# Two-layer trunk: gated linear attention mixer, dense FFN, top-two expert routing

A Trainium2 kernel in Tile, and a series of changes to it. Each change is traced through the code, then its result is given.

The kernel runs two layers over 256 rows held as two 128-row blocks: a mixer in each layer, a dense FFN in the first and eight routed experts in the second. Each matmul against streamed weights is done as three F32R matmuls on high and low parts (`mm3`), and a `Stream` loads weights by DMA into rotating `wt` slots and converts them ahead of use. Generator tasks advanced by `tick` interleave attention, gating, normalisation and routing with the matmul loops. Short-lived tiles rotate through tags such as `s2`, `s1`, `ch` and `cl`, and PSUM results through the four `psy` and four `psw` banks. Tile derives every semaphore and, when all slots of a tag are held, makes a tile wait until one has been released by the last use of an earlier tile.

## The inputs

The reference program's inputs, by name, type and shape:

~~~text
x: float32 [1, 256, 1024]
w_in: float32 [2, 1024, 2576]
gm_ws: float32 [2, 4, 128, 128]
gm_bs: float32 [2, 4, 128]
gm_ln_g: float32 [2, 512]
gm_ln_b: float32 [2, 512]
gla_wa2: float32 [2, 16, 256]
gla_ba: float32 [2, 256]
gla_norm_g: float32 [2, 512]
w_out: float32 [2, 1024, 1024]
ln_mix_g: float32 [2, 1024]
ln_mix_b: float32 [2, 1024]
ffn_w_gate: float32 [1, 1024, 2816]
ffn_w_up: float32 [1, 1024, 2816]
ffn_w_down: float32 [1, 2816, 1024]
router_w: float32 [1, 1024, 8]
exp_w_gate: float32 [1, 8, 1024, 3584]
exp_w_up: float32 [1, 8, 1024, 3584]
exp_w_down: float32 [1, 8, 3584, 1024]
ln_ffn_g: float32 [2, 1024]
ln_ffn_b: float32 [2, 1024]
~~~

## The kernel

This version passes the check below. Parts that the changes do not touch are left out, as marked.

~~~python
from contextlib import ExitStack
import concourse.bass as bass
import concourse.tile as tile
from concourse import mybir
from concourse.masks import make_identity
from concourse._compat import with_exitstack
F32 = mybir.dt.float32
F32R = mybir.dt.float32r
I32 = mybir.dt.int32
AF = mybir.ActivationFunctionType
ALU = mybir.AluOpType
AX = mybir.AxisListType
P = 128
D = 1024
KT = D // P
DEPTH = 2
H = 4
FF = 2816
FE = 3584
NE = 8
ALPHA = float((2 * DEPTH) ** 0.25)
LN_EPS = 1e-5
RMS_EPS = 1e-6
TAU = 16.0
NS = 15
NR = 6
NC = 3
NQ = 5
LEAD = 18
LEAD_E = 8
@with_exitstack
def trunk(ctx: ExitStack, tc: tile.TileContext, x, w_in, gm_ws, gm_bs, gm_ln_g, gm_ln_b, gla_wa2, gla_ba,
          gla_norm_g, w_out, ln_mix_g, ln_mix_b, ffn_g, ffn_u, ffn_d, router_w, exp_g, exp_u, exp_d,
          ln_ffn_g, ln_ffn_b, out):
    nc = tc.nc
    x = x[0]
    out = out[0]
    const = ctx.enter_context(tc.tile_pool(name="const", bufs=1))
    wt = ctx.enter_context(tc.tile_pool(name="wt", bufs=1))
    act = ctx.enter_context(tc.tile_pool(name="act", bufs=2))
    ps_y = ctx.enter_context(tc.tile_pool(name="psy", bufs=4, space=bass.MemoryType.PSUM))
    ps_w = ctx.enter_context(tc.tile_pool(name="psw", bufs=4, space=bass.MemoryType.PSUM))
    def f4(name, dt=F32, shape=(P, D)):
        return act.tile(list(shape), dt, tag="f4", name=name, bufs=2)
    def s2(name, dt=F32, shape=(P, 512)):
        return act.tile(list(shape), dt, tag="s2", name=name, bufs=13)
    def s1(name, dt=F32, shape=(P, 256)):
        return act.tile(list(shape), dt, tag="s1", name=name, bufs=8)
    def tiny(name, n, dt=F32):
        return act.tile([P, n], dt, tag="tiny", name=name, bufs=16, padded_shape=[P, 32])
    def psy(name, shape=(P, 512), dt=F32):
        return ps_y.tile(list(shape), dt, tag="y", name=name)
    def psw(name, shape=(P, 512), dt=F32):
        return ps_w.tile(list(shape), dt, tag="w", name=name)
    ctx.enter_context(tc.manual_schedule())
    xf = [f4(f"xin{tb}") for tb in range(2)]
    nc.sync.dma_start(xf[0], x[0:P, :])
    warm = const.tile([P, 1], F32, name="warm")
    nc.vector.memset(warm, 0.0)
    nc.scalar.activation(warm, warm, AF.Gelu)
    ident = const.tile([P, P], F32, name="ident")
    make_identity(nc, ident)
    tri = const.tile([P, P], F32, name="tri")
    nc.gpsimd.memset(tri, 1.0 / TAU)
    nc.gpsimd.affine_select(tri, tri, pattern=[[1, P]], compare_op=ALU.is_ge, fill=0.0, base=0,
                            channel_multiplier=-1)
    nc.gpsimd.memset(tri[0:64, 64:128], 0.0)
    suf = const.tile([P, P], F32, name="suf")
    nc.gpsimd.memset(suf, 1.0 / TAU)
    nc.gpsimd.affine_select(suf, suf, pattern=[[-1, P]], compare_op=ALU.is_ge, fill=0.0, base=-1,
                            channel_multiplier=1)
    nc.gpsimd.memset(suf[64:128, 0:64], 0.0)
    cmask = const.tile([P, 2], F32, name="cmask")
    nc.gpsimd.memset(cmask, 0.0)
    nc.gpsimd.memset(cmask[0:64, 0:1], 1.0)
    nc.gpsimd.memset(cmask[64:128, 1:2], 1.0)
    tri_r = const.tile([P, P], F32R, name="tri_r")
    nc.vector.tensor_copy(tri_r, tri)
    suf_r = const.tile([P, P], F32R, name="suf_r")
    nc.vector.tensor_copy(suf_r, suf)
    cind_r = const.tile([P, 2], F32R, name="cind_r")
    nc.vector.tensor_scalar(cind_r, cmask, 1.0 / TAU, None, op0=ALU.mult)
    mask_i = tri.bitcast(I32)
    mhalf = const.tile([P, 4], F32, name="mhalf")
    nc.gpsimd.memset(mhalf, -0.5)
    qbd = []
    scT = []
    for tb in range(2):
        t = const.tile([P, 2, 2, P], F32, name=f"qbd{tb}")
        nc.gpsimd.memset(t, 0.0)
        qbd.append(t)
        t = const.tile([P, H, P], F32, name=f"scT{tb}")
        nc.gpsimd.memset(t, 0.0)
        scT.append(t)
    idle = list(range(NS))
    class Stream:
        def __init__(self):
            self.plan, self.index, self.parts, self.raw, self.held = [], {}, {}, {}, {}
            self.loaded = self.split = self.freed = 0
            self.hold = False
            self.now = self.at = 0
            self.lead, self.reserve = LEAD, NR
        def add(self, key, src, a, b, pieces=1, ticks=4):
            self.index[key] = len(self.plan)
            self.plan.append((src, a, b, pieces, self.at))
            self.at += ticks
        def cols(self, key, w, c0, n, pieces=(1, 1), ticks=None):
            v = w[:, c0:c0 + n].rearrange("(k p) n -> p k n", p=P)
            kk = 2048 // n
            for u in range(KT // kk):
                self.add((*key, u), v[:, u * kk:u * kk + kk, :], kk, n, pieces[u], ticks or kk)
        def rows(self, key, w, r0, ticks=4):
            self.add(key, w[r0:r0 + 256, :].rearrange("(k p) n -> p k n", p=P), 2, D, 1, ticks)
        def slot(self, name, dt, a, b):
            n = idle.pop(0)
            t = wt.tile([P, 2048], dt, tag=f"w{n}", name=name)
            return t[:, 0:a * b].rearrange("p (a b) -> p a b", a=a), n
        def load(self):
            i = self.loaded
            src, a, b, pieces, _ = self.plan[i]
            self.raw[i] = r, _ = self.slot(f"r{i}", F32, a, b)
            n = a // pieces
            for q in range(0, a, n):
                nc.sync.dma_start(r[:, q:q + n, :], src[:, q:q + n, :])
            self.loaded += 1
        def convert(self):
            for _ in self.converting():
                pass
        def converting(self):
            i = self.split
            src, a, b, pieces, _ = self.plan[i]
            if i == self.loaded:
                self.load()
            r, slot = self.raw.pop(i)
            h, sh = self.slot(f"h{i}", F32R, a, b)
            l, sl = self.slot(f"l{i}", F32R, a, b)
# ... lines 137 to 156 left out
        def get(self, key):
            i = self.index[key]
            while self.split <= i:
                self.convert()
            return self.parts[i]
        def free(self, key):
            assert self.index[key] == self.freed, (key, self.index[key], self.freed)
            self.parts.pop(self.freed)
            idle.extend(self.held.pop(self.freed))
            self.freed += 1
    W = Stream()
    class Task:
        def __init__(self, gen):
            self.gen, self.wait, self.over = gen, 0, False
            side.append(self)
            self.step()
        def step(self):
            try:
                self.wait = next(self.gen)
            except StopIteration:
                self.over = True
        def finish(self):
            while not self.over:
                self.step()
    side = []
    def tick(n=1):
        for _ in range(n):
            for t in list(side):
                if not t.over:
                    t.wait -= 1
                    if t.wait <= 0:
                        t.step()
            side[:] = [t for t in side if not t.over]
            W.now += 1
            W.pump(0 if W.hold else 100)
    def mm3(ps, xh, xl, wh, wl, start, stop):
        nc.tensor.matmul(ps, xh, wh, start=start, stop=False)
        nc.tensor.matmul(ps, xh, wl, start=False, stop=False)
        nc.tensor.matmul(ps, xl, wh, start=False, stop=stop)
    def split(dst_h, dst_l, src):
        nc.scalar.activation(dst_h, src, AF.Copy)
        nc.vector.tensor_tensor(dst_l, src, dst_h.bitcast(F32), op=ALU.subtract)
    def bcast(v, n):
        return v.rearrange("(o n) -> o n", o=1).broadcast_to([P, n])
    def load_gb(g, b, nm):
        r = []
        for v, n in ((g, "g"), (b, "b")):
            r.append([])
            for hf in range(2):
                t = s2(f"{n}{nm}{hf}")
                nc.gpsimd.dma_start(t, bcast(v[hf * 512:hf * 512 + 512], 512))
                r[-1].append(t)
        return r
    def rsqrt(dst, src, eps, n):
        nc.vector.tensor_scalar(dst, src, eps, None, op0=ALU.add)
        nc.gpsimd.tensor_tensor(dst, dst, mhalf[:, 0:n], op=ALU.pow)
# ... lines 213 to 221 left out
    def to_T(tb, nm, xT):
        xh = act.tile([P, KT, P], F32R, tag="xh", name=f"xh{nm}{tb}")
        xl = act.tile([P, KT, P], F32R, tag="xl", name=f"xl{nm}{tb}")
        xT[tb] = xh, xl
        for hf in range(2):
# ... lines 227 to 231 left out
            if hf == 0:
                yield 2
    def ln_T(py, tb, gb, nm, xT, lag, release):
        W.hold = True
        st = tiny(f"st{nm}{tb}", 12)
# ... lines 237 to 245 left out
        if release:
            W.hold = False
            W.pump()
    def boundary(mm, py, gb, nm, xT, release=True):
        W.lead = 100
        mm(0)
        W.lead = LEAD
        t0 = Task(ln_T(py, 0, gb, nm, xT, 8, False))
        mm(1)
        t0.finish()
        return Task(ln_T(py, 1, gb, nm, xT, 10, release))
    def products(keys, xT, n, nm, done, ready=None, paired=False):
        if paired:
            for i, key in enumerate(keys):
                ps = [psw(f"{nm}{i}{tb}") for tb in range(2)]
                for u in range(2):
                    wh, wl = W.get((*key, u))
                    for tb in range(2):
                        xh, xl = xT[tb]
                        for j in range(4):
                            k = 4 * u + j
                            mm3(ps[tb], xh[:, k, :], xl[:, k, :], wh[:, j, :], wl[:, j, :], k == 0, k == KT - 1)
                            tick()
                        if u == 1:
                            done(i, tb, ps[tb])
                    W.free((*key, u))
            return
        for tb in range(2):
            if tb == 1 and ready is not None:
                ready.finish()
            for i, key in enumerate(keys):
                p = psw(f"{nm}{i}{tb}")
                kk = 2048 // n
                for u in range(KT // kk):
                    wh, wl = W.get((*key, u))
                    xh, xl = xT[tb]
                    for j in range(kk):
                        k = u * kk + j
                        mm3(p[:, 0:n], xh[:, k, :], xl[:, k, :], wh[:, j, :], wl[:, j, :], k == 0, k == KT - 1)
                        tick()
                    if tb == 1:
                        W.free((*key, u))
                done(i, tb, p)
    def transposed_parts(sg, nm, kt):
        tp = psw(f"th{nm}", (P, 4, P))
        for j in range(kt):
            nc.tensor.transpose(tp[:, j, :], sg[:, j * P:(j + 1) * P], ident)
        ch = act.tile([P, 4, P], F32R, tag="ch", name=f"ch{nm}", bufs=4)
        cl = act.tile([P, 4, P], F32R, tag="cl", name=f"cl{nm}", bufs=4)
        split(ch[:, 0:kt, :], cl[:, 0:kt, :], tp[:, 0:kt, :])
        return ch, cl
    def row_mm(py, key, ck, cl, first, last):
        wh, wl = W.get(key)
        for j in range(2):
            for hf in range(2):
                s = slice(hf * 512, hf * 512 + 512)
                mm3(py[hf], ck[:, j, :], cl[:, j, :], wh[:, j, s], wl[:, j, s], first and j == 0, last and j == 1)
            tick(2)
    wa_h, wa_l, wa2 = [], [], []
    stage = const.tile([P, P], F32, name="stage")
    nc.gpsimd.memset(stage, 0.0)
    cols = const.tile([P, H * DEPTH], F32, name="cols")
    def column_vectors():
        stp = psy("stp", (P, P))
        nc.tensor.transpose(stp, stage, ident)
        nc.vector.tensor_copy(cols, stp[:, 0:H * DEPTH])
    def bs_col(l, h):
        return cols[:, H * l + h:H * l + h + 1]
    def small_weights(l, queue, lag):
        t = s1(f"wa{l}", F32, (P, KT, 16))
        queue.dma_start(t, w_in[l, :, 2560:2576].rearrange("(k p) n -> p k n", p=P))
        t2 = const.tile([17, 256], F32, name=f"wa2_{l}")
        queue.dma_start(t2[0:16, :], gla_wa2[l])
        queue.dma_start(t2[16:17, :], gla_ba[l:l + 1, :])
        th = const.tile([P, KT, 16], F32R, name=f"wah{l}")
        tl = const.tile([P, KT, 16], F32R, name=f"wal{l}")
        yield lag
        split(th, tl, t)
        wa_h.append(th)
        wa_l.append(tl)
        wa2.append(t2)
    rw_h = const.tile([P, KT, NE], F32R, name="rw_h")
    rw_l = const.tile([P, KT, NE], F32R, name="rw_l")
    def router_weights():
        t = s1("rw", F32, (P, KT, NE))
        nc.gpsimd.dma_start(t, router_w[0].rearrange("(k p) n -> p k n", p=P))
        yield 40
        split(rw_h, rw_l, t)
    def mixer_plan(l):
        if l == 0:
            W.cols(("qk", l), w_in[l], 1024, 512, (4, 2), 8)
            W.cols(("v", l), w_in[l], 1536, 512, ticks=8)
        else:
            W.cols(("qk", l), w_in[l], 1024, 512)
            W.cols(("v", l), w_in[l], 1536, 512)
            W.at += 16
        W.cols(("gv", l), w_in[l], 512, 512)
        W.cols(("gu", l), w_in[l], 0, 512)
        W.at += 16
        W.cols(("og", l), w_in[l], 2048, 512)
        W.at += 8
        W.rows(("wo", l, 0), w_out[l], 0, 8)
        for u in range(1, 4):
            W.rows(("wo", l, u), w_out[l], u * 256)
        W.at += 12
# ... lines 351 to 362 left out
    def mixer(l, xT, small, ready, nxT):
# ... lines 364 to 368 left out
        def gated(i, tb, p):
            if i == 0:
                tasks["gv", tb] = Task(gated_v(tb, p))
            else:
                tasks["gu", tb] = Task(gated_u(tb, p))
# ... lines 374 to 421 left out
        def attend(i, tb, p):
            if i == 0:
                pqk[tb] = p
            else:
                vs[tb] = s2(f"v{l}{tb}")
                nc.scalar.activation(vs[tb], p, AF.Copy)
        def attention():
            yield 5 if l else 14
            z = psy(f"z{l}", (P, 2, 256))
            for tb in range(2):
                if tb == 1:
                    yield 6
                    if ready is not None:
                        ready.finish()
                xh, xl = xT[tb]
                pa = psy(f"pa{l}{tb}", (16, P))
                for k in range(KT):
                    mm3(pa, wa_h[l][:, k, :], wa_l[l][:, k, :], xh[:, k, :], xl[:, k, :], k == 0, k == KT - 1)
                aT = s1(f"aT{l}{tb}", F32, (17, P))
                nc.gpsimd.memset(aT, 1.0)
                nc.vector.tensor_copy(aT[0:16, :], pa)
                yield 5
                nc.tensor.matmul(z[:, tb, :], aT, wa2[l], start=True, stop=True)
            e = s2(f"e{l}", F32, (P, 2, 256))
            la = s2(f"la{l}", F32, (P, 2, 256))
            lh = s2(f"lh{l}", F32R, (P, 2, 256))
            ll = s2(f"ll{l}", F32R, (P, 2, 256))
            nc.scalar.activation(e, z, AF.Abs)
            nc.scalar.activation(e, e, AF.Exp, scale=-1.0)
            nc.scalar.activation(e, e, AF.Ln, bias=1.0)
            nc.vector.scalar_tensor_tensor(la, z, 0.0, e, op0=ALU.min, op1=ALU.subtract)
            split(lh, ll, la)
            yield 12
            pd = psy(f"pd{l}", (P, 2, 4))
            ebss, einvs = [], []
            for tb in range(2):
                pb = psy(f"pb{l}{tb}")
                for i, m in enumerate((tri_r, suf_r)):
                    o = pb[:, i * 256:i * 256 + 256]
                    nc.tensor.matmul(o, m, lh[:, tb, :], start=True, stop=False)
                    nc.tensor.matmul(o, m, ll[:, tb, :], start=False, stop=True)
                for p in range(2):
                    o = pd[:, tb, p * 2:p * 2 + 2]
                    nc.tensor.matmul(o, lh[:, tb, p * P:p * P + P], cind_r, start=True, stop=False)
                    nc.tensor.matmul(o, ll[:, tb, p * P:p * P + P], cind_r, start=False, stop=True)
                ebs = s2(f"ebs{l}{tb}")
                nc.scalar.activation(ebs, pb, AF.Exp)
                einv = s1(f"einv{l}{tb}")
                nc.scalar.activation(einv, pb[:, 0:256], AF.Exp, scale=-1.0)
                ebss.append(ebs)
                einvs.append(einv)
            dec = tiny(f"dec{l}", 8)
            nc.scalar.activation(dec, pd.rearrange("p a b -> p (a b)"), AF.Exp)
            yield 3
            qks, kdms, kTs = [], [], []
            for tb in range(2):
                ebs = ebss[tb]
                qk = s2(f"qkd{l}{tb}")
                nc.vector.scalar_tensor_tensor(qk[:, 0:256], pqk[tb][:, 0:256], 0.125, ebs[:, 0:256],
                                               op0=ALU.mult, op1=ALU.mult)
                nc.vector.tensor_tensor(qk[:, 256:512], pqk[tb][:, 256:512], einvs[tb], op=ALU.mult)
                kdm = s2(f"kdm{l}{tb}", F32, (P, 2, 256))
                for c in range(2):
                    if tb == 1 and c == 1:
                        continue
                    nc.vector.scalar_tensor_tensor(kdm[:, c, :], pqk[tb][:, 256:512], cmask[:, c:c + 1],
                                                   ebs[:, 256:512], op0=ALU.mult, op1=ALU.mult)
                qks.append(qk)
                kdms.append(kdm)
            for tb in range(2):
                yield 4
                pt = psy(f"qkT{l}{tb}")
                for j in range(4):
                    nc.tensor.transpose(pt[:, j * P:(j + 1) * P], qks[tb][:, j * P:(j + 1) * P], ident)
                kT = s1(f"kT{l}{tb}", F32, (P, 2, P))
                nc.scalar.activation(kT.rearrange("p a b -> p (a b)"), pt[:, 256:512], AF.Copy)
                for hh in range(2):
                    r = slice(64 * hh, 64 * hh + 64)
                    nc.scalar.activation(qbd[tb][r, :, hh, :], pt[r, 0:256].rearrange("p (a b) -> p a b", a=2),
                                         AF.Copy)
                kTs.append(kT)
            S = [None] * 4
            for c in range(3):
                tb = c // 2
                pk = psy(f"kv{l}{c}", (P, 2, 256))
                for p in range(2):
                    nc.tensor.matmul(pk[:, p, :], kdms[tb][:, c % 2, p * P:p * P + P],
# ... lines 509 to 521 left out
            for tb in range(2):
                psc = psy(f"sc{l}{tb}", (P, H, P))
                for p in range(2):
                    nc.tensor.matmul(psc[:, 2 * p:2 * p + 2, :], kTs[tb][:, p, :], qbd[tb][:, p, :, :],
                                     start=True, stop=True)
                nc.vector.copy_predicated(scT[tb], mask_i.unsqueeze(1).to_broadcast([P, H, P]), psc)
            for tb in range(2):
                yield 3
                po = psy(f"o{l}{tb}", (P, H, P))
                for h in range(H):
                    p, hh = divmod(h, 2)
                    for c in (2 * tb, 2 * tb + 1):
                        r = slice(64 * (c % 2), 64 * (c % 2) + 64)
                        nc.tensor.matmul(po[r, h, :], scT[tb][:, h, r], vs[tb][:, h * P:(h + 1) * P], start=True,
                                         stop=c == 0)
                        if c > 0:
                            nc.tensor.matmul(po[r, h, :], qbd[tb][:, p, hh, r], S[c][:, p, :], start=False, stop=True)
                sq = s2(f"sq{l}{tb}", F32, (P, H, P))
                nc.scalar.activation(sq, po, AF.Square)
                ms = tiny(f"ms{l}{tb}", 4)
                nc.vector.tensor_reduce(ms, sq, axis=AX.X, op=ALU.add)
                nc.vector.tensor_scalar(ms, ms, 1.0 / P, RMS_EPS, op0=ALU.mult, op1=ALU.add)
                nc.gpsimd.tensor_tensor(ms, ms, mhalf, op=ALU.pow)
                on = s2(f"on{l}{tb}", F32, (P, H, P))
                for h in range(H):
                    nc.vector.scalar_tensor_tensor(on[:, h, :], po[:, h, :], ms[:, h:h + 1],
                                                   ngb[:, h * P:(h + 1) * P], op0=ALU.mult, op1=ALU.mult)
                ons[tb] = on
        def out_gate(i, tb, p):
            tasks["og", tb] = Task(gate_o(tb, p))
        def gate_o(tb, p):
            sg = s2(f"sg{l}{tb}")
            nc.scalar.activation(sg, p, AF.Silu)
            tasks["att"].finish()
            nc.vector.tensor_tensor(sg, ons[tb].rearrange("p a b -> p (a b)"), sg, op=ALU.mult)
            yield 3
            cat[tb][1] = transposed_parts(sg, f"b{l}{tb}", 4)
        tasks["att"] = Task(attention())
        products([("qk", l), ("v", l)], xT, 512, f"qv{l}", attend, ready, l == 0)
        products([("gv", l), ("gu", l)], xT, 512, f"gm{l}", gated)
        products([("og", l)], xT, 512, f"og{l}", out_gate)
        gb = load_gb(ln_mix_g[l], ln_mix_b[l], f"mix{l}")
        py = [[psy(f"wo{l}{tb}{hf}") for hf in range(2)] for tb in range(2)]
        def out_mm(u, tb):
            tasks["gu", tb].finish()
            if u >= 2:
                tasks["og", tb].finish()
            ch, cl = cat[tb][u // 2]
            s = slice(2 * (u % 2), 2 * (u % 2) + 2)
            row_mm(py[tb], ("wo", l, u), ch[:, s, :], cl[:, s, :], u == 0, u == 3)
            if tb == 1:
                W.free(("wo", l, u))
        out_mm(0, 0)
        out_mm(0, 1)
        return boundary(lambda tb: [out_mm(u, tb) for u in (1, 2, 3)], py, gb, f"m{l}", nxT,
                        l + 1 < DEPTH)
    def hidden(pg, pu, nm, n):
        sg = s2(f"sg{nm}")
        nc.scalar.activation(sg[:, 0:n], pg[:, 0:n], AF.Silu)
        nc.vector.tensor_tensor(sg[:, 0:n], pu[:, 0:n], sg[:, 0:n], op=ALU.mult)
        return sg
    GROUPS = [(c, min(512, FF - c)) for c in range(0, FF, 512)]
    def ffn_plan():
        for g, (c0, n) in enumerate(GROUPS):
            W.cols(("fg", g), ffn_g[0], c0, n)
            W.cols(("fu", g), ffn_u[0], c0, n)
            W.at += 16
            if 0 < g < len(GROUPS) - 1:
                for u in range(2):
                    W.rows(("fd", 2 * g - 2 + u), ffn_d[0], ((g - 1) * 2 + u) * 256, 8)
        for u in range(FF // 256 - 3, FF // 256):
            W.rows(("fd", u), ffn_d[0], u * 256)
        W.at += 12
    def ffn(xT, ready, nxT, between):
        nu = FF // 256
        py = [[psy(f"fy{tb}{hf}") for hf in range(2)] for tb in range(2)]
        hT = {}
        def down(u, tb):
            if (u // 2, tb, 0) in hT:
                hT[u // 2, tb, 0].finish()
            ch, cl = hT[u // 2, tb]
            s = slice(2 * (u % 2), 2 * (u % 2) + 2)
            row_mm(py[tb], ("fd", u), ch[:, s, :], cl[:, s, :], u == 0, u == nu - 1)
            if tb == 1:
                W.free(("fd", u))
        for g, (c0, n) in enumerate(GROUPS):
            pgs = {}
            def finish(tb, pu, g=g, n=n):
                sg = hidden(pgs[tb], pu, f"f{g}{tb}", n)
                yield 4
                hT[g, tb] = transposed_parts(sg, f"f{g}{tb}", n // P)
            def done(i, tb, p):
                if i == 0:
                    pgs[tb] = p
                else:
                    hT[g, tb, 0] = Task(finish(tb, p))
# ... lines 618 to 626 left out
    NG = FE // 512
# ... lines 628 to 640 left out
    def moe_constants():
        iota = const.tile([P, P], F32, name="iota")
        nc.gpsimd.iota(iota, pattern=[[1, P]], base=0, channel_multiplier=0, allow_small_or_imprecise_dtypes=True)
        pri = const.tile([P, NE], F32, name="pri")
        nc.gpsimd.iota(pri, pattern=[[-1, NE]], base=NE, channel_multiplier=0, allow_small_or_imprecise_dtypes=True)
        ut = const.tile([P, P], F32, name="ut")
        nc.gpsimd.memset(ut, 1.0)
        nc.gpsimd.affine_select(ut, ut, pattern=[[1, P]], compare_op=ALU.is_ge, fill=0.0, base=-1,
                                channel_multiplier=-1)
        ones = const.tile([P, P], F32, name="ones")
        nc.gpsimd.memset(ones, 1.0)
        ecst = const.tile([P, 2], F32, name="ecst")
        nc.gpsimd.memset(ecst, 2.718281828459045)
        return iota, pri, ut, ones, ecst
    def moe(xT, ready, consts):
        iota, pri, ut, ones, ecst = consts
        lg = const.tile([P, 2, NE], F32, name="lg")
        plt = psy("plt", (P, 2, NE))
        lTs = []
        def logits(tb):
            xh, xl = xT[tb]
            pl = psy(f"lg{tb}", (NE, P))
            for k in range(KT):
                mm3(pl, rw_h[:, k, :], rw_l[:, k, :], xh[:, k, :], xl[:, k, :], k == 0, k == KT - 1)
            lT = s1(f"lT{tb}", F32, (NE, P))
            nc.scalar.activation(lT, pl, AF.Copy)
            lTs.append(lT)
        def bc(t):
            return t.to_broadcast([P, 2, NE])
        pri_b = pri.unsqueeze(1).to_broadcast([P, 2, NE])
        def first_max(src, nm):
            m = const.tile([P, 2, 1], F32, name=f"m{nm}")
            nc.vector.tensor_reduce(m, src, axis=AX.X, op=ALU.max)
            q = const.tile([P, 2, NE], F32, name=f"q{nm}")
            nc.vector.tensor_tensor(q, src, bc(m), op=ALU.is_equal)
            nc.vector.tensor_tensor(q, q, pri_b, op=ALU.mult)
            r = const.tile([P, 2, 1], F32, name=f"r{nm}")
            nc.vector.tensor_reduce(r, q, axis=AX.X, op=ALU.max)
            nc.vector.tensor_tensor(q, q, bc(r), op=ALU.is_equal)
            return m, q
        sel = const.tile([P, 2, NE], F32, name="sel")
        rk = const.tile([P, 2, NE], F32, name="rk")
        gates = const.tile([P, 2, NE], F32, name="gates")
        cnt_i = const.tile([P, 1], I32, name="cnt_i")
        x2 = [[None, None], [None, None]]
        def parts_of_x(tb):
            for part in range(2):
                x2[tb][part] = [s2(f"x2{part}{tb}{hf}", F32R) for hf in range(2)]
            for hf in range(2):
                split(x2[tb][0][hf], x2[tb][1][hf], xf[tb][:, hf * 512:hf * 512 + 512])
        def routing():
            yield 2
            logits(0)
            yield 14
            ready.finish()
            parts_of_x(0)
            logits(1)
            parts_of_x(1)
            yield 2
            for tb in range(2):
                nc.tensor.transpose(plt[:, tb, :], lTs[tb], ident[0:NE, 0:NE])
            nc.vector.tensor_copy(lg, plt)
            m1, oh1 = first_max(lg, "1")
            lg2 = const.tile([P, 2, NE], F32, name="lg2")
            nc.vector.scalar_tensor_tensor(lg2, oh1, -3.0e38, lg, op0=ALU.mult, op1=ALU.add)
            m2, oh2 = first_max(lg2, "2")
            nc.vector.tensor_tensor(sel, oh1, oh2, op=ALU.add)
            W.pump(1, 100)
            yield 6
            pr = psy("pr", (P, 2, NE))
            nc.tensor.matmul(pr[:, 0, :], ut, sel[:, 0, :], start=True, stop=True)
            nc.tensor.matmul(pr[:, 1, :], ut, sel[:, 1, :], start=True, stop=False)
            nc.tensor.matmul(pr[:, 1, :], ones, sel[:, 0, :], start=False, stop=True)
            pc = psy("pc", (P, NE))
            for tb in range(2):
                nc.tensor.matmul(pc, ones, sel[:, tb, :], start=tb == 0, stop=tb == 1)
            nc.vector.scalar_tensor_tensor(rk, pr, 1.0, sel, op0=ALU.add, op1=ALU.mult)
            nc.vector.tensor_scalar(rk, rk, -1.0, None, op0=ALU.add)
            experts[0].one_hot()
            W.pump(1, 100)
            yield 3
            yield from experts[0].gather()
            W.hold = False
            yield 60
            cnt = const.tile([P, 1], F32, name="cnt")
            nc.vector.tensor_reduce(cnt, pc, axis=AX.X, op=ALU.max)
            nc.vector.tensor_copy(cnt_i, cnt)
            w12 = const.tile([P, 2, 2], F32, name="w12")
            dl = const.tile([P, 2], F32, name="dl")
            nc.vector.tensor_tensor(dl, m2[:, :, 0], m1[:, :, 0], op=ALU.subtract)
            nc.gpsimd.tensor_tensor(dl, ecst, dl, op=ALU.pow)
            nc.vector.tensor_scalar(w12[:, 0, :], dl, 1.0, None, op0=ALU.add)
            nc.vector.reciprocal(w12[:, 0, :], w12[:, 0, :])
            nc.vector.tensor_tensor(w12[:, 1, :], dl, w12[:, 0, :], op=ALU.mult)
            for tb in range(2):
                nc.vector.tensor_scalar(gates[:, tb, :], oh1[:, tb, :], w12[:, 0, tb:tb + 1], None, op0=ALU.mult)
                nc.vector.scalar_tensor_tensor(gates[:, tb, :], oh2[:, tb, :], w12[:, 1, tb:tb + 1], gates[:, tb, :],
                                               op0=ALU.mult, op1=ALU.add)
                nc.vector.tensor_scalar(xf[tb], xf[tb], ALPHA, None, op0=ALU.mult)
        class Expert:
            def __init__(self, nm, rank, gate):
                self.nm, self.rank, self.gate = nm, rank, gate
                self.hT = {}
            def one_hot(self):
                nm = self.nm
                self.oh = act.tile([P, 2, P], F32R, tag="oh", name=f"oh{nm}")
                for tb in range(2):
                    nc.vector.tensor_scalar(self.oh[:, tb, :], iota, self.rank(tb), None, op0=ALU.is_equal)
# ... lines 749 to 756 left out
            def gather_from_scratch(self):
                self.one_hot()
                yield 4
                yield from self.gather()
            def gather(self):
# ... lines 762 to 765 left out
                self.pt = act.tile([P, 2, P], F32R, tag="pt", name=f"pt{nm}")
                nc.scalar.activation(self.pt, tp, AF.Copy)
                xh = act.tile([P, KT, P], F32R, tag="xh", name=f"exh{nm}")
                xl = act.tile([P, KT, P], F32R, tag="xl", name=f"exl{nm}")
                self.x = xh, xl
                for hf in range(2):
                    p = psw(f"gx{nm}{hf}", (P, 4, P))
                    self.pick(p, lambda tb, part, j: x2[tb][part][hf][:, j * P:(j + 1) * P])
                    split(xh[:, hf * 4:hf * 4 + 4, :], xl[:, hf * 4:hf * 4 + 4, :], p)
                    if hf == 0:
                        yield 2
            def product(self, units, nm):
                xh, xl = self.x
                p = psw(nm)
                for u, ((wh, wl), free) in enumerate(units):
                    for j in range(4):
                        k = 4 * u + j
                        mm3(p, xh[:, k, :], xl[:, k, :], wh[:, j, :], wl[:, j, :], k == 0, k == KT - 1)
                        tick()
                    free()
                return p
            def finish(self, g, pg, pu):
                sg = hidden(pg, pu, f"e{self.nm}{g}", 512)
                yield 13
                self.hT[g] = transposed_parts(sg, f"e{self.nm}{g}", 4)
            def down(self, g, units):
                if g == 0:
                    self.y = [psy(f"ey{self.nm}{hf}") for hf in range(2)]
                ch, cl = self.hT[g]
                for u, ((wh, wl), free) in enumerate(units):
                    for j in range(2):
                        k = 2 * u + j
                        for hf in range(2):
                            s = slice(hf * 512, hf * 512 + 512)
                            mm3(self.y[hf], ch[:, k, :], cl[:, k, :], wh[:, j, s], wl[:, j, s],
                                g == 0 and k == 0, g == NG - 1 and k == 3)
                        tick(2)
                    free()
            def scatter(self):
                yp = []
                for hf in range(2):
                    yh = act.tile([P, 512], F32R, tag="ch", name=f"yh{self.nm}{hf}", bufs=4)
                    yl = act.tile([P, 512], F32R, tag="cl", name=f"yl{self.nm}{hf}", bufs=4)
                    split(yh, yl, self.y[hf])
                    yp.append((yh, yl))
                yield 3
                for hf in range(2):
                    yh, yl = yp[hf]
                    s = slice(hf * 512, hf * 512 + 512)
                    for tb in range(2):
                        p = psw(f"sc{self.nm}{hf}{tb}")
                        nc.tensor.matmul(p, self.pt[:, tb, :], yh, start=True, stop=False)
                        nc.tensor.matmul(p, self.pt[:, tb, :], yl, start=False, stop=True)
                        nc.vector.scalar_tensor_tensor(xf[tb][:, s], p, self.gate(tb), xf[tb][:, s],
                                                       op0=ALU.mult, op1=ALU.add)
                    yield 2
        def stream(keys):
            for key in keys:
                yield W.get(key), lambda: W.free(key)
        experts = [Expert(str(e), lambda tb, e=e: rk[:, tb, e:e + 1], lambda tb, e=e: gates[:, tb, e:e + 1])
                   for e in range(NE)]
        pgs = {}
        first = [None, None]
        tasks = {}
        def first_done(i, tb, p):
            if i == 0:
                pgs[tb] = p
                return
            sg = hidden(pgs[tb], p, f"e0_{tb}", 512)
            first[tb] = s2(f"sh{tb}", F32R), s2(f"sl{tb}", F32R)
            split(*first[tb], sg)
        W.reserve = NQ
        tasks["route"] = Task(routing())
        products([("eg", 0, 0), ("eu", 0, 0)], xT, 512, "e0", first_done, ready)
        while W.hold:
            tasks["route"].step()
        W.lead, W.reserve = LEAD_E, NC
        def first_hidden():
            yield 4
            p = psw("gh", (P, 4, P))
            experts[0].pick(p, lambda tb, part, j: first[tb][part][:, j * P:(j + 1) * P])
            ch = act.tile([P, 4, P], F32R, tag="ch", name="che0f", bufs=4)
            cl = act.tile([P, 4, P], F32R, tag="cl", name="cle0f", bufs=4)
            split(ch, cl, p)
            experts[0].hT[0] = ch, cl
        prev = (experts[0], 0)
        hidden_tasks = {}
        for e, ex in enumerate(experts):
            for g in range(NG):
# ... lines 855 to 867 left out
                if pgr == NG - 1:
                    Task(px.scatter())
                prev = (ex, g)
                hidden_tasks[e, g] = task
                if g == NG - 3 and e + 1 < NE:
                    tasks["gather", e + 1] = Task(experts[e + 1].gather_from_scratch())
        px, pgr = prev
        hidden_tasks[NE - 1, NG - 1].finish()
        px.down(pgr, stream([("ed", int(px.nm), pgr, u) for u in range(2)]))
        Task(px.scatter()).finish()
        most = nc.values_load(cnt_i[0:1, 0:1], min_val=0, max_val=2 * P)
        with tc.If(most > P):
            num = const.tile([P, 1], F32, name="num")
            nc.vector.memset(num, 0.0)
            eid = const.tile([P, NE], F32, name="eid")
            nc.vector.tensor_scalar(eid, pri, -1.0, float(NE), op0=ALU.mult, op1=ALU.add)
            with tc.For_i(0, NE) as ei:
                mine = tiny("mine", NE)
                nc.vector.tensor_scalar(mine, eid, num, None, op0=ALU.is_equal)
                rg = tiny("rg", 4)
                for i, t in enumerate((rk, gates)):
                    for tb in range(2):
                        pick = tiny(f"pick{i}{tb}", NE)
                        nc.vector.tensor_tensor(pick, t[:, tb, :], mine, op=ALU.mult)
                        nc.vector.tensor_reduce(rg[:, i * 2 + tb:i * 2 + tb + 1], pick, axis=AX.X, op=ALU.add)
                nc.vector.tensor_scalar(rg[:, 0:2], rg[:, 0:2], float(-P), None, op0=ALU.add)
                nc.vector.tensor_scalar(num, num, 1.0, None, op0=ALU.add)
                def w(t):
                    return t[0, bass.ds(ei, 1)].rearrange("o a b -> (o a) b")
                def units(plan):
                    own = Stream()
                    plan(own)
                    for key in list(own.index):
                        yield own.get(key), lambda: own.free(key)
                def cols_of(t, g):
                    return units(lambda o: o.cols((), w(t), g * 512, 512))
                def rows_of(g):
                    return units(lambda o: [o.rows((u,), w(exp_d), (g * 2 + u) * 256) for u in range(2)])
                ex = Expert("z", lambda tb: rg[:, tb:tb + 1], lambda tb: rg[:, 2 + tb:3 + tb])
                Task(ex.gather_from_scratch()).finish()
                for g in range(NG):
                    pg = ex.product(cols_of(exp_g, g), f"egz{g}")
                    pu = ex.product(cols_of(exp_u, g), f"euz{g}")
                    Task(ex.finish(g, pg, pu)).finish()
                    ex.down(g, rows_of(g))
                Task(ex.scatter()).finish()
    mixer_plan(0)
    ffn_plan()
    mixer_plan(1)
    moe_plan()
    W.load()
    nc.sync.dma_start(xf[1], x[P:2 * P, :])
    W.load()
    wa = small_weights(0, nc.sync, 0)
    next(wa)
    W.load()
    for l in range(DEPTH):
        nc.sync.dma_start(stage[H * l:H * l + H, :], gm_bs[l])
    small = mixer_small(0, nc.sync)
    pre = psy("pre", (P, P))
    for _ in range(14):
        nc.tensor.transpose(pre, ident, ident)
# ... lines 930 to 939 left out
    W.convert()
    for _ in wa:
        pass
    W.pump()
    nxT = [None, None]
    ready = mixer(0, xT, small, None, nxT)
    xT, nxT = nxT, [None, None]
    def small_of_1():
        small.append(mixer_small(1, nc.gpsimd))
    small = []
    ready = ffn(xT, ready, nxT, {0: lambda: Task(small_weights(1, nc.gpsimd, 40)), 1: lambda: Task(router_weights()),
                                 2: small_of_1})
    xT, nxT = nxT, [None, None]
    ready = mixer(1, xT, small[0], ready, nxT)
    consts = moe_constants()
    moe(nxT, ready, consts)
    gb = load_gb(ln_ffn_g[1], ln_ffn_b[1], "ffn1")
    for tb in range(2):
        st = tiny(f"stz{tb}", 12)
        for hf in range(2):
            nc.vector.bn_stats(st[:, hf * 6:hf * 6 + 6], xf[tb][:, hf * 512:hf * 512 + 512])
        norm(xf[tb], st, *gb, f"z{tb}")
        for hf in range(2):
            s = slice(hf * 512, hf * 512 + 512)
            nc.sync.dma_start(out[tb * P:(tb + 1) * P, s], xf[tb][:, s])
_INS = ['x', 'w_in', 'gm_ws', 'gm_bs', 'gm_ln_g', 'gm_ln_b', 'gla_wa2', 'gla_ba', 'gla_norm_g', 'w_out',
        'ln_mix_g', 'ln_mix_b', 'ffn_w_gate', 'ffn_w_up', 'ffn_w_down', 'router_w', 'exp_w_gate', 'exp_w_up',
        'exp_w_down', 'ln_ffn_g', 'ln_ffn_b']
def kernel(**inputs):
    import numpy as np
# ... lines 970 to 973 left out
    for name in _INS:
        a = np.ascontiguousarray(inputs[name])
        arrays[f"in_{name}"] = a
        args.append(nc.dram_tensor(f"in_{name}", a.shape, mybir.dt.from_np(a.dtype), kind="ExternalInput").ap())
    args.append(nc.dram_tensor("out_0", (1, 256, D), F32, kind="ExternalOutput").ap())
# ... lines 979 to 983 left out
~~~

## The check

Each version is built for the chip and then run in the instruction-level simulator with its race detector on. The run must end, and the outputs must be finite and agree with the reference within bounds. A version can fail by a data race (a PSUM bank conflict among them), a semaphore race, a deadlock, NaN or inf, wrong values, a read of memory that it has not written, or a refusal by the build. The simulator fills memory that was never written with NaN and refuses most reads of bytes that still belong to an earlier tile. Tile gives a tile its slot at its first write; tiles of one tag take their slots in the order in which the code first writes them, while other ready work may be reordered; a deadlock over slots is found when the kernel is built.

## Change 1, to the kernel above

This one passes the check and is taken as given; some later changes start from it.

~~~diff
--- before.py
+++ after.py
@@ -23,9 +23,13 @@
 RMS_EPS = 1e-6
 TAU = 16.0
 NS = 15
+NX = 2
 NR = 6
 NC = 3
 NQ = 5
+NB2 = 13
+NB1 = 7
+NBT = 15
 LEAD = 18
 LEAD_E = 8
 @with_exitstack
@@ -38,16 +42,18 @@
     const = ctx.enter_context(tc.tile_pool(name="const", bufs=1))
     wt = ctx.enter_context(tc.tile_pool(name="wt", bufs=1))
     act = ctx.enter_context(tc.tile_pool(name="act", bufs=2))
+    mix_only = ctx.enter_context(ExitStack())
+    mix = mix_only.enter_context(tc.tile_pool(name="mix", bufs=1))
     ps_y = ctx.enter_context(tc.tile_pool(name="psy", bufs=4, space=bass.MemoryType.PSUM))
     ps_w = ctx.enter_context(tc.tile_pool(name="psw", bufs=4, space=bass.MemoryType.PSUM))
     def f4(name, dt=F32, shape=(P, D)):
         return act.tile(list(shape), dt, tag="f4", name=name, bufs=2)
     def s2(name, dt=F32, shape=(P, 512)):
-        return act.tile(list(shape), dt, tag="s2", name=name, bufs=13)
+        return act.tile(list(shape), dt, tag="s2", name=name, bufs=NB2)
     def s1(name, dt=F32, shape=(P, 256)):
-        return act.tile(list(shape), dt, tag="s1", name=name, bufs=8)
+        return mix.tile(list(shape), dt, tag="s1", name=name, bufs=NB1)
     def tiny(name, n, dt=F32):
-        return act.tile([P, n], dt, tag="tiny", name=name, bufs=16, padded_shape=[P, 32])
+        return act.tile([P, n], dt, tag="tiny", name=name, bufs=NBT, padded_shape=[P, 32])
     def psy(name, shape=(P, 512), dt=F32):
         return ps_y.tile(list(shape), dt, tag="y", name=name)
     def psw(name, shape=(P, 512), dt=F32):
@@ -60,12 +66,12 @@
     nc.scalar.activation(warm, warm, AF.Gelu)
     ident = const.tile([P, P], F32, name="ident")
     make_identity(nc, ident)
-    tri = const.tile([P, P], F32, name="tri")
+    tri = s2("tri")[:, 0:P]
     nc.gpsimd.memset(tri, 1.0 / TAU)
     nc.gpsimd.affine_select(tri, tri, pattern=[[1, P]], compare_op=ALU.is_ge, fill=0.0, base=0,
                             channel_multiplier=-1)
     nc.gpsimd.memset(tri[0:64, 64:128], 0.0)
-    suf = const.tile([P, P], F32, name="suf")
+    suf = s2("suf")[:, 0:P]
     nc.gpsimd.memset(suf, 1.0 / TAU)
     nc.gpsimd.affine_select(suf, suf, pattern=[[-1, P]], compare_op=ALU.is_ge, fill=0.0, base=-1,
                             channel_multiplier=1)
@@ -74,25 +80,26 @@
     nc.gpsimd.memset(cmask, 0.0)
     nc.gpsimd.memset(cmask[0:64, 0:1], 1.0)
     nc.gpsimd.memset(cmask[64:128, 1:2], 1.0)
-    tri_r = const.tile([P, P], F32R, name="tri_r")
+    tri_r = mix.tile([P, P], F32R, name="tri_r")
     nc.vector.tensor_copy(tri_r, tri)
-    suf_r = const.tile([P, P], F32R, name="suf_r")
+    suf_r = mix.tile([P, P], F32R, name="suf_r")
     nc.vector.tensor_copy(suf_r, suf)
     cind_r = const.tile([P, 2], F32R, name="cind_r")
     nc.vector.tensor_scalar(cind_r, cmask, 1.0 / TAU, None, op0=ALU.mult)
-    mask_i = tri.bitcast(I32)
+    mask_i = tri_r.bitcast(I32)
     mhalf = const.tile([P, 4], F32, name="mhalf")
     nc.gpsimd.memset(mhalf, -0.5)
     qbd = []
     scT = []
     for tb in range(2):
-        t = const.tile([P, 2, 2, P], F32, name=f"qbd{tb}")
+        t = mix.tile([P, 2, 2, P], F32, name=f"qbd{tb}")
         nc.gpsimd.memset(t, 0.0)
         qbd.append(t)
-        t = const.tile([P, H, P], F32, name=f"scT{tb}")
+        t = mix.tile([P, H, P], F32, name=f"scT{tb}")
         nc.gpsimd.memset(t, 0.0)
         scT.append(t)
     idle = list(range(NS))
+    room = [wt] * NS
     class Stream:
         def __init__(self):
             self.plan, self.index, self.parts, self.raw, self.held = [], {}, {}, {}, {}
@@ -113,7 +120,7 @@
             self.add(key, w[r0:r0 + 256, :].rearrange("(k p) n -> p k n", p=P), 2, D, 1, ticks)
         def slot(self, name, dt, a, b):
             n = idle.pop(0)
-            t = wt.tile([P, 2048], dt, tag=f"w{n}", name=name)
+            t = room[n].tile([P, 2048], dt, tag=f"w{n}", name=name)
             return t[:, 0:a * b].rearrange("p (a b) -> p a b", a=a), n
         def load(self):
             i = self.loaded
@@ -560,6 +567,11 @@
         products([("qk", l), ("v", l)], xT, 512, f"qv{l}", attend, ready, l == 0)
         products([("gv", l), ("gu", l)], xT, 512, f"gm{l}", gated)
         products([("og", l)], xT, 512, f"og{l}", out_gate)
+        if l == DEPTH - 1:
+            mix_only.close()
+            more = ctx.enter_context(tc.tile_pool(name="more", bufs=1))
+            room.extend([more] * NX)
+            idle.extend(range(NS, NS + NX))
         gb = load_gb(ln_mix_g[l], ln_mix_b[l], f"mix{l}")
         py = [[psy(f"wo{l}{tb}{hf}") for hf in range(2)] for tb in range(2)]
         def out_mm(u, tb):
@@ -662,7 +674,7 @@
             pl = psy(f"lg{tb}", (NE, P))
             for k in range(KT):
                 mm3(pl, rw_h[:, k, :], rw_l[:, k, :], xh[:, k, :], xl[:, k, :], k == 0, k == KT - 1)
-            lT = s1(f"lT{tb}", F32, (NE, P))
+            lT = s2(f"lT{tb}", F32, (NE, P))
             nc.scalar.activation(lT, pl, AF.Copy)
             lTs.append(lT)
         def bc(t):
~~~

## Change 2, on top of change 1

~~~diff
--- before.py
+++ after.py
@@ -22,12 +22,12 @@
 LN_EPS = 1e-5
 RMS_EPS = 1e-6
 TAU = 16.0
-NS = 15
+NS = 16
 NX = 2
 NR = 6
 NC = 3
 NQ = 5
-NB2 = 13
+NB2 = 12
 NB1 = 7
 NBT = 15
 LEAD = 18
@@ -319,13 +319,13 @@
     def bs_col(l, h):
         return cols[:, H * l + h:H * l + h + 1]
     def small_weights(l, queue, lag):
-        t = s1(f"wa{l}", F32, (P, KT, 16))
+        t = s2(f"wa{l}", F32, (P, KT, 16))
         queue.dma_start(t, w_in[l, :, 2560:2576].rearrange("(k p) n -> p k n", p=P))
-        t2 = const.tile([17, 256], F32, name=f"wa2_{l}")
+        t2 = mix.tile([17, 256], F32, tag="wa2", name=f"wa2_{l}")
         queue.dma_start(t2[0:16, :], gla_wa2[l])
         queue.dma_start(t2[16:17, :], gla_ba[l:l + 1, :])
-        th = const.tile([P, KT, 16], F32R, name=f"wah{l}")
-        tl = const.tile([P, KT, 16], F32R, name=f"wal{l}")
+        th = mix.tile([P, KT, 16], F32R, tag="wah", name=f"wah{l}")
+        tl = mix.tile([P, KT, 16], F32R, tag="wal", name=f"wal{l}")
         yield lag
         split(th, tl, t)
         wa_h.append(th)
@@ -334,7 +334,7 @@
     rw_h = const.tile([P, KT, NE], F32R, name="rw_h")
     rw_l = const.tile([P, KT, NE], F32R, name="rw_l")
     def router_weights():
-        t = s1("rw", F32, (P, KT, NE))
+        t = s2("rw", F32, (P, KT, NE))
         nc.gpsimd.dma_start(t, router_w[0].rearrange("(k p) n -> p k n", p=P))
         yield 40
         split(rw_h, rw_l, t)
~~~

The change adds a weight slot, cuts `s2` to 12 buffers, moves the staging tiles of `small_weights` and `router_weights` into `s2`, and lets both layers share `wa2`, `wah` and `wal` in `mix`. Two things are to be checked: whether `x2`, `first` and the `sg` of `first_done` fit together in 12 `s2` slots, and whether layer 0's last reads of the shared tiles precede layer 1's writes.

`parts_of_x` writes two parts by two halves for each block, 8 `s2` tiles that `gather` reads for every expert up to `experts[7]`. `first_done` adds a pair in `first` for each block, and `hidden` adds `sg`. At block 1 the `lT` tiles and block 0's `sg` have had their last readers, yet 8 + `sh0` + `sl0` + `sg` + `sh1` fill all 12 slots. `split` must now write `sl1`, a thirteenth.

The subtract that writes `sl1` reads `sg` and `sh1`, so neither is released before it. `sh0` and `sl0` are read in `first_hidden`, where `pick` fills one tile `p` from `first[tb][part]` of both blocks and so needs `sl1`. `tc.manual_schedule()` keeps TensorE's matmuls in the written order, so the gathers of later experts stand behind that `pick` and `x2` stays held. The circle is closed.

For the shared tiles, `gate_o` finishes `attention` within `mixer(0, ...)`, and `small_weights(1, ...)` starts inside the later `ffn`. Layer 0's reads come first; that place holds.

Verdict: it deadlocks.

Result: the version deadlocked.

~~~text
DeadlockException: Deadlock detected!
Tile sl1_3505 (needed by I-3507, InstTensorTensor from kernel.py::205) is waiting for a slot of tag 's2' of pool 'act' (bufs=12); all of that tag's slots are held by sge0_1_3501, sh0_3346, sh1_3504, sl0_3347, x2000_3300, x2001_3301, x2010_3335, x2011_3336, x2100_3302, x2101_3303, x2110_3337, x2111_3338.
Tile r81_3584 (needed by I-3585, InstDMACopy from kernel.py::131) is waiting for a slot of tag 'w9' of pool 'wt' (bufs=1); all of that tag's slots are held by r69_3130.
If the tiles on a line above must be live at the same time, raise bufs= for their tag or give some of them another tag.
  line 991, in kernel: with tile.TileContext(nc) as tc:
~~~

## Change 3, on top of change 1

~~~diff
--- before.py
+++ after.py
@@ -27,9 +27,9 @@
 NR = 6
 NC = 3
 NQ = 5
-NB2 = 13
+NB2 = 12
 NB1 = 7
-NBT = 15
+NBT = 16
 LEAD = 18
 LEAD_E = 8
 @with_exitstack
@@ -319,13 +319,13 @@
     def bs_col(l, h):
         return cols[:, H * l + h:H * l + h + 1]
     def small_weights(l, queue, lag):
-        t = s1(f"wa{l}", F32, (P, KT, 16))
+        t = s2(f"wa{l}", F32, (P, KT, 16))
         queue.dma_start(t, w_in[l, :, 2560:2576].rearrange("(k p) n -> p k n", p=P))
-        t2 = const.tile([17, 256], F32, name=f"wa2_{l}")
+        t2 = mix.tile([17, 256], F32, tag="wa2", name=f"wa2_{l}")
         queue.dma_start(t2[0:16, :], gla_wa2[l])
         queue.dma_start(t2[16:17, :], gla_ba[l:l + 1, :])
-        th = const.tile([P, KT, 16], F32R, name=f"wah{l}")
-        tl = const.tile([P, KT, 16], F32R, name=f"wal{l}")
+        th = mix.tile([P, KT, 16], F32R, tag="wah", name=f"wah{l}")
+        tl = mix.tile([P, KT, 16], F32R, tag="wal", name=f"wal{l}")
         yield lag
         split(th, tl, t)
         wa_h.append(th)
@@ -334,7 +334,7 @@
     rw_h = const.tile([P, KT, NE], F32R, name="rw_h")
     rw_l = const.tile([P, KT, NE], F32R, name="rw_l")
     def router_weights():
-        t = s1("rw", F32, (P, KT, NE))
+        t = s2("rw", F32, (P, KT, NE))
         nc.gpsimd.dma_start(t, router_w[0].rearrange("(k p) n -> p k n", p=P))
         yield 40
         split(rw_h, rw_l, t)
~~~

The change cuts `s2` to 12 buffers, raises `tiny` to 16, stages `small_weights` and `router_weights` in `s2`, and gives both layers one `mix` buffer each for `wa2`, `wah` and `wal`. Two things are to be checked: whether 12 `s2` slots cover `x2`, `first` and `sg` when `first_done` splits the second block, and whether layer 1's writes of `wa2`, `wah` and `wal` follow layer 0's last reads.

Routing waits 2 + 14 ticks, and the two products of block 0 take 2 × 8 = 16, so `parts_of_x` has written both blocks' 8 `x2` tiles before `first_done` makes its first `sg`. Block 0 leaves `sh0` and `sl0` in `s2`: 10 slots. Block 1 adds its `sg` from `hidden` and then `sh1`: 12 slots. The second line of `split` asks for `sl1`, and the tag has no slot left.

That subtract is the reader for which `sg` and `sh1` are being kept. `sh0` and `sl0` go only after `pick` in `first_hidden`, whose tile `p` is built from both blocks, `sl1` included. `x2` is read again in each `gather` to `experts[7]`, and `tc.manual_schedule()` keeps TensorE's matmuls in the written order, so these wait behind the same `pick`. Each of the 12 holders waits for `sl1`, and `sl1` waits for one of them.

`wa2`, `wah` and `wal` of layer 0 are read in `attention`, which `gate_o` finishes before `mixer(0, ...)` returns. `ffn` starts layer 1's copy afterwards, so one buffer each is enough. The sixteenth `tiny` buffer serves another tag.

Verdict: it deadlocks.

Result: the version deadlocked.

~~~text
DeadlockException: Deadlock detected!
Tile sl1_3503 (needed by I-3505, InstTensorTensor from kernel.py::205) is waiting for a slot of tag 's2' of pool 'act' (bufs=12); all of that tag's slots are held by sge0_1_3499, sh0_3344, sh1_3502, sl0_3345, x2000_3298, x2001_3299, x2010_3333, x2011_3334, x2100_3300, x2101_3301, x2110_3335, x2111_3336.
Tile r80_3582 (needed by I-3583, InstDMACopy from kernel.py::131) is waiting for a slot of tag 'w12' of pool 'wt' (bufs=1); all of that tag's slots are held by r69_3151.
If the tiles on a line above must be live at the same time, raise bufs= for their tag or give some of them another tag.
  line 991, in kernel: with tile.TileContext(nc) as tc:
~~~

## Change 4, on top of change 1

This one passes the check and is taken as given; some later changes start from it.

~~~diff
--- before.py
+++ after.py
@@ -22,12 +22,12 @@
 LN_EPS = 1e-5
 RMS_EPS = 1e-6
 TAU = 16.0
-NS = 15
+NS = 16
 NX = 2
 NR = 6
 NC = 3
 NQ = 5
-NB2 = 13
+NB2 = 10
 NB1 = 7
 NBT = 15
 LEAD = 18
@@ -319,13 +319,13 @@
     def bs_col(l, h):
         return cols[:, H * l + h:H * l + h + 1]
     def small_weights(l, queue, lag):
-        t = s1(f"wa{l}", F32, (P, KT, 16))
+        t = s2(f"wa{l}", F32, (P, KT, 16))
         queue.dma_start(t, w_in[l, :, 2560:2576].rearrange("(k p) n -> p k n", p=P))
-        t2 = const.tile([17, 256], F32, name=f"wa2_{l}")
+        t2 = mix.tile([17, 256], F32, tag="wa2", name=f"wa2_{l}")
         queue.dma_start(t2[0:16, :], gla_wa2[l])
         queue.dma_start(t2[16:17, :], gla_ba[l:l + 1, :])
-        th = const.tile([P, KT, 16], F32R, name=f"wah{l}")
-        tl = const.tile([P, KT, 16], F32R, name=f"wal{l}")
+        th = mix.tile([P, KT, 16], F32R, tag="wah", name=f"wah{l}")
+        tl = mix.tile([P, KT, 16], F32R, tag="wal", name=f"wal{l}")
         yield lag
         split(th, tl, t)
         wa_h.append(th)
@@ -334,7 +334,7 @@
     rw_h = const.tile([P, KT, NE], F32R, name="rw_h")
     rw_l = const.tile([P, KT, NE], F32R, name="rw_l")
     def router_weights():
-        t = s1("rw", F32, (P, KT, NE))
+        t = s2("rw", F32, (P, KT, NE))
         nc.gpsimd.dma_start(t, router_w[0].rearrange("(k p) n -> p k n", p=P))
         yield 40
         split(rw_h, rw_l, t)
@@ -450,14 +450,13 @@
                 yield 5
                 nc.tensor.matmul(z[:, tb, :], aT, wa2[l], start=True, stop=True)
             e = s2(f"e{l}", F32, (P, 2, 256))
-            la = s2(f"la{l}", F32, (P, 2, 256))
             lh = s2(f"lh{l}", F32R, (P, 2, 256))
             ll = s2(f"ll{l}", F32R, (P, 2, 256))
             nc.scalar.activation(e, z, AF.Abs)
             nc.scalar.activation(e, e, AF.Exp, scale=-1.0)
             nc.scalar.activation(e, e, AF.Ln, bias=1.0)
-            nc.vector.scalar_tensor_tensor(la, z, 0.0, e, op0=ALU.min, op1=ALU.subtract)
-            split(lh, ll, la)
+            nc.vector.scalar_tensor_tensor(e, z, 0.0, e, op0=ALU.min, op1=ALU.subtract)
+            split(lh, ll, e)
             yield 12
             pd = psy(f"pd{l}", (P, 2, 4))
             ebss, einvs = [], []
@@ -483,17 +482,16 @@
             qks, kdms, kTs = [], [], []
             for tb in range(2):
                 ebs = ebss[tb]
-                qk = s2(f"qkd{l}{tb}")
-                nc.vector.scalar_tensor_tensor(qk[:, 0:256], pqk[tb][:, 0:256], 0.125, ebs[:, 0:256],
+                nc.vector.scalar_tensor_tensor(ebs[:, 0:256], pqk[tb][:, 0:256], 0.125, ebs[:, 0:256],
                                                op0=ALU.mult, op1=ALU.mult)
-                nc.vector.tensor_tensor(qk[:, 256:512], pqk[tb][:, 256:512], einvs[tb], op=ALU.mult)
                 kdm = s2(f"kdm{l}{tb}", F32, (P, 2, 256))
                 for c in range(2):
                     if tb == 1 and c == 1:
                         continue
                     nc.vector.scalar_tensor_tensor(kdm[:, c, :], pqk[tb][:, 256:512], cmask[:, c:c + 1],
                                                    ebs[:, 256:512], op0=ALU.mult, op1=ALU.mult)
-                qks.append(qk)
+                nc.vector.tensor_tensor(ebs[:, 256:512], pqk[tb][:, 256:512], einvs[tb], op=ALU.mult)
+                qks.append(ebs)
                 kdms.append(kdm)
             for tb in range(2):
                 yield 4
@@ -549,7 +547,7 @@
                 nc.vector.tensor_reduce(ms, sq, axis=AX.X, op=ALU.add)
                 nc.vector.tensor_scalar(ms, ms, 1.0 / P, RMS_EPS, op0=ALU.mult, op1=ALU.add)
                 nc.gpsimd.tensor_tensor(ms, ms, mhalf, op=ALU.pow)
-                on = s2(f"on{l}{tb}", F32, (P, H, P))
+                on = sq
                 for h in range(H):
                     nc.vector.scalar_tensor_tensor(on[:, h, :], po[:, h, :], ms[:, h:h + 1],
                                                    ngb[:, h * P:(h + 1) * P], op0=ALU.mult, op1=ALU.mult)
@@ -844,7 +842,7 @@
                 pgs[tb] = p
                 return
             sg = hidden(pgs[tb], p, f"e0_{tb}", 512)
-            first[tb] = s2(f"sh{tb}", F32R), s2(f"sl{tb}", F32R)
+            first[tb] = [act.tile([P, 512], F32R, tag=t, name=f"{t}e{tb}", bufs=4) for t in ("ch", "cl")]
             split(*first[tb], sg)
         W.reserve = NQ
         tasks["route"] = Task(routing())
~~~

## Change 5, on top of change 1

~~~diff
--- before.py
+++ after.py
@@ -319,13 +319,13 @@
     def bs_col(l, h):
         return cols[:, H * l + h:H * l + h + 1]
     def small_weights(l, queue, lag):
-        t = s1(f"wa{l}", F32, (P, KT, 16))
+        t = s2(f"wa{l}", F32, (P, KT, 16))
         queue.dma_start(t, w_in[l, :, 2560:2576].rearrange("(k p) n -> p k n", p=P))
-        t2 = const.tile([17, 256], F32, name=f"wa2_{l}")
+        t2 = mix.tile([17, 256], F32, tag="wa2", name=f"wa2_{l}")
         queue.dma_start(t2[0:16, :], gla_wa2[l])
         queue.dma_start(t2[16:17, :], gla_ba[l:l + 1, :])
-        th = const.tile([P, KT, 16], F32R, name=f"wah{l}")
-        tl = const.tile([P, KT, 16], F32R, name=f"wal{l}")
+        th = mix.tile([P, KT, 16], F32R, tag="wah", name=f"wah{l}")
+        tl = mix.tile([P, KT, 16], F32R, tag="wal", name=f"wal{l}")
         yield lag
         split(th, tl, t)
         wa_h.append(th)
@@ -567,11 +567,6 @@
         products([("qk", l), ("v", l)], xT, 512, f"qv{l}", attend, ready, l == 0)
         products([("gv", l), ("gu", l)], xT, 512, f"gm{l}", gated)
         products([("og", l)], xT, 512, f"og{l}", out_gate)
-        if l == DEPTH - 1:
-            mix_only.close()
-            more = ctx.enter_context(tc.tile_pool(name="more", bufs=1))
-            room.extend([more] * NX)
-            idle.extend(range(NS, NS + NX))
         gb = load_gb(ln_mix_g[l], ln_mix_b[l], f"mix{l}")
         py = [[psy(f"wo{l}{tb}{hf}") for hf in range(2)] for tb in range(2)]
         def out_mm(u, tb):
@@ -674,7 +669,7 @@
             pl = psy(f"lg{tb}", (NE, P))
             for k in range(KT):
                 mm3(pl, rw_h[:, k, :], rw_l[:, k, :], xh[:, k, :], xl[:, k, :], k == 0, k == KT - 1)
-            lT = s2(f"lT{tb}", F32, (NE, P))
+            lT = s1(f"lT{tb}", F32, (NE, P))
             nc.scalar.activation(lT, pl, AF.Copy)
             lTs.append(lT)
         def bc(t):
~~~

The change keeps `mix` open to the end without the `more` slots, returns `lT` to `s1`, stages `small_weights` in `s2`, and shares `wa2`, `wah` and `wal` between the layers. Two things are to be checked: whether layer 1's writes of the single-buffered `wa2`, `wah` and `wal` wait only on layer 0 reads already issued, and whether the 13 `s2` slots cover the added `wa` tiles.

Layer 0 reads `wah` and `wal` in the `pa` matmuls and `wa2` in the `z` matmul, all inside `attention`. `gate_o` calls `tasks["att"].finish()` during `mixer(0, ...)`, so these matmuls are issued before that call returns. `small_weights(1, nc.gpsimd, 40)` is handed to `ffn`, which is called next. Its DMAs and its `split` wait for matmuls that need nothing from layer 1, and `wa_h[1]` is appended only after that `split`. One buffer per tag holds.

In `s2`, layer 0's `wa` tile has one reader, `split(th, tl, t)`, which runs when `for _ in wa` drains the generator ahead of `mixer(0, ...)`. Layer 1's tile is split after 40 ticks of `ffn`, from its own DMA into two `mix` buffers. Neither release asks for another `s2` slot. The fullest printed point comes later, at block 1 of `first_done`: 8 `x2` tiles, `sh0`, `sl0`, `sg`, `sh1` and `sl1` make 13. Both `wa` tiles are gone by then and `lT` sits in `s1`, so the thirteenth slot is there.

Verdict: it passes the check.

Result: the version passed the check.

## Change 6, on top of change 4

~~~diff
--- before.py
+++ after.py
@@ -27,7 +27,7 @@
 NR = 6
 NC = 3
 NQ = 5
-NB2 = 10
+NB2 = 12
 NB1 = 7
 NBT = 15
 LEAD = 18
@@ -842,7 +842,7 @@
                 pgs[tb] = p
                 return
             sg = hidden(pgs[tb], p, f"e0_{tb}", 512)
-            first[tb] = [act.tile([P, 512], F32R, tag=t, name=f"{t}e{tb}", bufs=4) for t in ("ch", "cl")]
+            first[tb] = s2(f"sh{tb}", F32R), s2(f"sl{tb}", F32R)
             split(*first[tb], sg)
         W.reserve = NQ
         tasks["route"] = Task(routing())
~~~

The change raises `s2` from 10 to 12 buffers and takes the `first` tiles from `s2` instead of the `ch` and `cl` tags. Two things are to be checked: whether `x2`, both pairs in `first` and the second `sg` can hold slots together among 12 `s2` buffers, and whether the two added `s2` buffers fit in SBUF beside 16 weight slots and `mix`.

With `first` in `s2`, each `first_done` split takes two slots of that tag beside the `sg` it reads. `x2` already has 2 blocks × 2 parts × 2 halves = 8. Block 0 leaves `sh0` and `sl0`, and its `sg` is released by its own `split`, so block 1 starts from 10. Its `sg` and `sh1` make 12, and the subtract in `split` then needs a slot for `sl1`.

`sg` and `sh1` are inputs of that very subtract. `sh0` and `sl0` wait for `first_hidden`, where `pick` takes `first[tb][part]` of both blocks into one `p`, which needs `sl1`. `x2` waits for the gathers of `experts[1]` to `experts[7]`. These begin at group `NG - 3` = 4, after group 0's `pick`, and `tc.manual_schedule()` keeps TensorE's matmuls in the written order. No holder can let go before `sl1` is written.

On space, two [P, 512] F32 buffers add 4 KiB per partition. `s2` at 24 KiB, 16 weight slots at 128 and `mix` at 18 come to 170 KiB of the 224 active, before the tiles of the other tags and of `const`. Whatever is spare gives the tag no thirteenth slot.

Verdict: it deadlocks.

Result: the version deadlocked.

~~~text
DeadlockException: Deadlock detected!
Tile sl1_3495 (needed by I-3497, InstTensorTensor from kernel.py::205) is waiting for a slot of tag 's2' of pool 'act' (bufs=12); all of that tag's slots are held by sge0_1_3491, sh0_3336, sh1_3494, sl0_3337, x2000_3290, x2001_3291, x2010_3325, x2011_3326, x2100_3292, x2101_3293, x2110_3327, x2111_3328.
Tile r81_3574 (needed by I-3575, InstDMACopy from kernel.py::131) is waiting for a slot of tag 'w9' of pool 'wt' (bufs=1); all of that tag's slots are held by r69_3120.
If the tiles on a line above must be live at the same time, raise bufs= for their tag or give some of them another tag.
  line 989, in kernel: with tile.TileContext(nc) as tc:
~~~

## Change 7, on top of change 4

~~~diff
--- before.py
+++ after.py
@@ -30,6 +30,7 @@
 NB2 = 10
 NB1 = 7
 NBT = 15
+YH = 11
 LEAD = 18
 LEAD_E = 8
 @with_exitstack
@@ -842,7 +843,7 @@
                 pgs[tb] = p
                 return
             sg = hidden(pgs[tb], p, f"e0_{tb}", 512)
-            first[tb] = [act.tile([P, 512], F32R, tag=t, name=f"{t}e{tb}", bufs=4) for t in ("ch", "cl")]
+            first[tb] = s2(f"sh{tb}", F32R), s2(f"sl{tb}", F32R)
             split(*first[tb], sg)
         W.reserve = NQ
         tasks["route"] = Task(routing())
@@ -881,6 +882,9 @@
                 hidden_tasks[e, g] = task
                 if g == NG - 3 and e + 1 < NE:
                     tasks["gather", e + 1] = Task(experts[e + 1].gather_from_scratch())
+        gb, _ = W.slot("gb", F32, 2, D)
+        for i, v in enumerate((ln_ffn_g[1], ln_ffn_b[1])):
+            nc.sync.dma_start(gb[:, i, :], bcast(v, D))
         px, pgr = prev
         hidden_tasks[NE - 1, NG - 1].finish()
         px.down(pgr, stream([("ed", int(px.nm), pgr, u) for u in range(2)]))
@@ -921,6 +925,7 @@
                     Task(ex.finish(g, pg, pu)).finish()
                     ex.down(g, rows_of(g))
                 Task(ex.scatter()).finish()
+        return [[gb[:, i, hf * 512:hf * 512 + 512] for hf in range(2)] for i in range(2)]
     mixer_plan(0)
     ffn_plan()
     mixer_plan(1)
@@ -962,8 +967,7 @@
     xT, nxT = nxT, [None, None]
     ready = mixer(1, xT, small[0], ready, nxT)
     consts = moe_constants()
-    moe(nxT, ready, consts)
-    gb = load_gb(ln_ffn_g[1], ln_ffn_b[1], "ffn1")
+    gb = moe(nxT, ready, consts)
     for tb in range(2):
         st = tiny(f"stz{tb}", 12)
         for hf in range(2):
~~~

The change takes the `first` tiles from `s2` at 10 buffers, defines an unused `YH`, and loads the final norm's `gb` into a weight slot inside `moe`, which returns it. Two things are to be checked: whether `x2`, `first` and `sg` fit together in 10 `s2` slots during `first_done`, and whether the slot taken for `gb` is idle and stays unused by later streams until `norm` reads it.

`routing` steps after 2 + 14 = 16 ticks, just as block 0's second product ends, so all 8 `x2` tiles precede the first `sg` of `first_done` in the tag's order. `lT0` and `lT1` hold the other two slots until the transposes into `plt` read them. Block 0's `sg` takes one and `sh0` the other: 10 of 10. The subtract in `split` now needs `sl0`.

It reads `sg` and `sh0` itself, so neither goes first. `x2` is read in every `gather` up to `experts[7]`. The later gathers begin at group `NG - 3` = 4, behind the `pick` of `first_hidden`, which takes `first[0][1]`, the missing `sl0`. `tc.manual_schedule()` keeps TensorE's matmuls in the written order, so those gathers cannot pass that `pick`. The circle closes at block 0, before block 1 asks for anything.

`W.slot("gb", F32, 2, D)` pops an index from `idle` when only the two last `ed` units remain. `free` returns only what `held` records, so the loop's own streams cannot draw that index, and `gb` survives until `norm`. `YH` is read nowhere.

Verdict: it deadlocks.

Result: the version deadlocked.

~~~text
DeadlockException: Deadlock detected!
Tile r73_3382 (needed by I-3383, InstDMACopy from kernel.py::132) is waiting for a slot of tag 'w15' of pool 'wt' (bufs=1); all of that tag's slots are held by r65_3005.
Tile sl0_3337 (needed by I-3339, InstTensorTensor from kernel.py::206) is waiting for a slot of tag 's2' of pool 'act' (bufs=10); all of that tag's slots are held by sge0_0_3333, sh0_3336, x2000_3290, x2001_3291, x2010_3325, x2011_3326, x2100_3292, x2101_3293, x2110_3327, x2111_3328.
If the tiles on a line above must be live at the same time, raise bufs= for their tag or give some of them another tag.
  line 993, in kernel: with tile.TileContext(nc) as tc:
~~~
